# A change to a kernel

A Trainium2 kernel in Tile for eight cores. Each change is traced through the code before it is run; then its result is given, and at the end why.

## The inputs

From the reference program:

~~~python
D_MODEL = 1024
BATCH = 1
SEQ = 256
DEPTH = 1
ATTN_WIDTH = D_MODEL // 2
CONV_WIDTH = D_MODEL - ATTN_WIDTH
HEAD_DIM = 64
N_HEADS = ATTN_WIDTH // HEAD_DIM
CONV_GROUPS = 8
MOBA_BLOCK = 256
MOBA_TOPK = 3
QUERY_CHUNK = 32
CONV_K = 3
D_FF = 256 * math.ceil(8 * D_MODEL / 3 / 256)
IN_COLS = 3 * ATTN_WIDTH + 3 * CONV_WIDTH
RMS_EPS = 1e-6
NEG_BIG = -1e30
kernel_name = "hymba_moba_shortconv_convffn_adaln"
_first_inputs = setup_float32
_narrow_inputs = setup_float32
_drawn_inputs = setup_float32
def setup_float32(seed: int = 0) -> dict:
    key = jax.random.key(0)
    ks = jax.random.split(key, 20)
    f32 = jnp.float32
    def nrm(k, shape, scale):
        return jax.random.normal(k, shape, f32) * scale
    L = DEPTH
    return {
        "x": nrm(ks[0], (BATCH, SEQ, D_MODEL), 1.0),
        "c": nrm(ks[1], (BATCH, D_MODEL), 1.0),
        "w_ada": nrm(ks[2], (L, D_MODEL, 6 * D_MODEL), 0.5 * D_MODEL ** -0.5),
        "b_ada": nrm(ks[3], (L, 6 * D_MODEL), 0.01),
        "g_mix": 1.0 + nrm(ks[4], (L, D_MODEL), 0.02),
        "w_in": nrm(ks[5], (L, D_MODEL, IN_COLS), D_MODEL ** -0.5),
        "conv_w": nrm(ks[6], (L, CONV_K, CONV_WIDTH), CONV_K ** -0.5),
        "conv_b": nrm(ks[7], (L, CONV_WIDTH), 0.01),
        "g_attn_out": 1.0 + nrm(ks[8], (L, ATTN_WIDTH), 0.02),
        "g_conv_out": 1.0 + nrm(ks[9], (L, CONV_WIDTH), 0.02),
        "w_out": nrm(ks[10], (L, D_MODEL, D_MODEL), D_MODEL ** -0.5),
        "g_ffn": 1.0 + nrm(ks[11], (L, D_MODEL), 0.02),
        "w_up": nrm(ks[12], (L, D_MODEL, 2 * D_FF), D_MODEL ** -0.5),
        "ffn_conv_w": nrm(ks[13], (L, CONV_K, 2 * D_FF), CONV_K ** -0.5),
        "ffn_conv_b": nrm(ks[14], (L, 2 * D_FF), 0.01),
        "w_down": nrm(ks[15], (L, D_FF, D_MODEL), D_FF ** -0.5),
        "g_final": 1.0 + nrm(ks[16], (D_MODEL,), 0.02),
    }
def setup_float32(seed=0):
    import zlib
    import numpy as np
    out = dict(_first_inputs(seed))
    spreads = {}
    factors = {'b_ada': 3.99,
     'g_mix': 6.605,
     'conv_b': 64.0,
     'g_attn_out': 25.749,
     'g_conv_out': 25.562,
     'g_ffn': 8.0,
     'ffn_conv_b': 33.066,
     'g_final': 8.289}
    for name, (base, spread) in spreads.items():
        noise = np.random.default_rng([zlib.crc32(name.encode()), seed]).standard_normal(out[name].shape)
        drawn = base * np.exp(spread * noise) if base else spread * noise
        out[name] = __import__('jax').numpy.asarray(drawn.astype(out[name].dtype))
    for name, factor in factors.items():
        out[name] = (out[name] * factor).astype(out[name].dtype)
    return out
def setup_float32(seed=0):
    out = dict(_narrow_inputs(seed))
    wider = {'conv_b': 4.96, 'g_attn_out': 3.53, 'g_conv_out': 3.55, 'g_final': 3.28}
    for name, times in wider.items():
        mean = out[name].mean()
        out[name] = (mean + times * (out[name] - mean)).astype(out[name].dtype)
    return out
def setup_float32(seed=0):
    import zlib
    import numpy as np
    out = dict(_drawn_inputs(seed))
    spreads = {}
    factors = {}
    for name, (base, spread) in spreads.items():
        noise = np.random.default_rng([zlib.crc32(name.encode()), seed]).standard_normal(out[name].shape)
        drawn = base * np.exp(spread * noise) if base else spread * noise
        out[name] = __import__('jax').numpy.asarray(drawn.astype(out[name].dtype))
    for name, factor in factors.items():
        out[name] = (out[name] * factor).astype(out[name].dtype)
    return out
def setup_inputs():
    return {k: jnp.asarray(v).astype(jnp.bfloat16) for k, v in setup_float32(0).items()}
~~~

## The kernel

This version passes the check below. Parts that the changes do not touch are left out, as marked.

~~~python
import concourse.bass as bass
from concourse import mybir
ALL = ("core_a", "core_b", "hbm")
BF = mybir.dt.bfloat16
F32 = mybir.dt.float32
FR = mybir.dt.float32r
OP = mybir.AluOpType
AF = mybir.ActivationFunctionType
AX = mybir.AxisListType
EPS = 1e-6
NEG = -1e30
BIG = 40.0
def input_shard_spec():
    return {
        "c": (None, ALL),
        "w_ada": (None, ALL, None),
        "conv_w": (None, None, ALL),
        "conv_b": (None, ALL),
# ... lines 19 to 25 stand in the diff
    out = outs[0]
    with tc.sbuf_pool(name="sb", bufs=1) as sb, tc.psum_pool(name="ps", bufs=7) as ps:
        _body(tc, nc, ins, out, sb, ps)
def _body(tc, nc, ins, out, sb, ps):
    V, A, G, T, S = nc.vector, nc.scalar, nc.gpsimd, nc.tensor, nc.sync
    def tile(shape, dt, name):
        return sb.tile(shape, dt, name=name)
    def bank(dt=F32):
        n = 512 if dt == F32 else 1024
        return ps.tile([128, n], dt, name="bank", tag="bank")
    def after(later, earlier):
        tc.add_manual_dep(
            later.ins, earlier.ins.name,
            mybir.DependencyInfo(mybir.DependencyClass.Sync, mybir.DependencyReason.DATA),
            reason="load order",
        )
    e1 = tile([128, 8, 16], F32, "e1")
    e1b = tile([128, 8, 24], F32, "e1b")
    e1c = tile([128, 8, 8], F32, "e1c")
# ... lines 45 to 56 stand in the diff
        replica_groups=[list(range(8))],
        shared_outs=[b[:] for b in bufs],
        sems=len(bufs),
    ) as cc:
        with tc.manual_schedule():
            slot = iter(cc.sems)
            def send(dst, src, pattern, kind="repeat", **sizes):
                sem = next(slot)
                kw = {"sizes": sizes} if sizes else {}
                inc = cc.remote_dma_broadcast_einops(
                    dst[:], src, remote_sem=sem, **{kind: pattern}, **kw
                )
                cc.wait_inc(sem, inc, acquire=[dst[:]])
            cT = tile([128, 1], BF, "cT")
            S.dma_start(out=cT[:], in_=ins["c"][0, :].rearrange("(p o) -> p o", o=1))
            A.preload_act_table_set("natural_log_exp_and_others")
            wa1 = tile([128, 2048], BF, "wa1")
            for h in range(2):
                S.dma_start(out=wa1[:, 1024 * h : 1024 * h + 1024],
                            in_=ins["w_ada"][0, :, 1024 * h : 1024 * h + 1024])
            xt = tile([128, 2, 1024], BF, "xt")
            S.dma_start(out=xt[:, 0, :], in_=ins["x"][0, 0:128, :])
            rows = tile([64, 128], BF, "rows")
            S.dma_start(out=rows[0:48, :], in_=ins["b_ada"][0, :].rearrange("(j p) -> j p", p=128))
            S.dma_start(out=rows[48:56, :], in_=ins["g_mix"][0, :].rearrange("(j p) -> j p", p=128))
            S.dma_start(out=rows[56:64, :], in_=ins["g_ffn"][0, :].rearrange("(j p) -> j p", p=128))
            S.dma_start(out=xt[:, 1, :], in_=ins["x"][0, 128:256, :])
            pid = S.partition_id()
            in_v = ins["w_in"][0, :, :].rearrange("(k p) (j c) -> p k j c", p=128, c=512)
            wi = tile([128, 8, 6, 64], BF, "wi")
            def load_wi(slot_j, j):
                return S.dma_start(out=wi[:, :, slot_j, :], in_=in_v[:, :, j, bass.ds(pid * 64, 64)])
            onew = tile([128, 512], BF, "onew")
            V.memset(onew[:], 1.0)
            ones = onew[:, 0:128]
            eps = tile([128, 1], F32, "eps")
            V.memset(eps[:], EPS)
            mhalf = tile([128, 1], F32, "mhalf")
            V.memset(mhalf[:], -0.5)
            o512 = tile([128, 128], BF, "o512")
            V.memset(o512[:], 1.0 / 512)
            o16 = tile([128, 128], BF, "o16")
            V.memset(o16[:], 1.0 / 16)
            o1024 = tile([128, 128], BF, "o1024")
            V.memset(o1024[:], 1.0 / 1024)
# ... lines 102 to 104 left out
            V.tensor_copy(out=pc[hi, 0:2], in_=pcz[hi, :])
            rt = tile([128, 3, 2, 258], BF, "rt")
            frow = tile([8, 384], BF, "frow")
            V.memset(frow[:], 0.0)
            warm = ps.tile([128, 512], F32, name="warm", tag="warm", bufs=1)
            def fill(n):
                for _ in range(n):
                    T.matmul(warm[:], lhsT=ones, rhs=onew[:], start=True, stop=True)
            fill(7)
            gpid = G.partition_id()
            vpid = V.partition_id()
            ident = tile([128, 128], BF, "ident")
            G.affine_select(
                out=ident[:], in_=ones, pattern=[[-1, 128]], compare_op=OP.is_equal,
                fill=0.0, base=0, channel_multiplier=1,
            )
            slopes = tile([128, 8], F32, "slopes")
            for h in range(8):
                G.memset(slopes[:, h : h + 1], 2.0 ** -(h + 1))
            slope = tile([128, 1], F32, "slope")
            G.tensor_copy(out=slope[:], in_=slopes[:, bass.ds(gpid, 1)])
            dist = tile([128, 2, 256], F32, "dist")
            G.iota(dist[:], pattern=[[-128, 2], [1, 256]], base=0, channel_multiplier=-1,
                   allow_small_or_imprecise_dtypes=True)
            fw_v = ins["ffn_conv_w"][0, :, :].rearrange("k (h c) -> k h c", h=2)
            fb_v = ins["ffn_conv_b"][0, :].rearrange("(h c) -> h c", h=2)
            for h in range(2):
                G.dma_start(out=frow[3 * h : 3 * h + 3, 0:352], in_=fw_v[:, h, bass.ds(gpid * 352, 352)])
            G.dma_start(out=frow[6:8, 0:352], in_=fb_v[:, bass.ds(gpid * 352, 352)])
            sc = tile([128, 8], F32, "sc")
            V.tensor_scalar(out=sc[:, 0:1], in0=cT[:], scalar1=-1.0, scalar2=BIG, op0=OP.mult, op1=OP.min)
            A.activation(out=sc[:, 1:2], in_=sc[:, 0:1], func=AF.Exp)
            V.tensor_scalar(out=sc[:, 2:3], in0=sc[:, 1:2], scalar1=1.0, scalar2=None, op0=OP.add)
            V.reciprocal(out=sc[:, 3:4], in_=sc[:, 2:3])
            silc = tile([128, 2], BF, "silc")
            V.tensor_tensor(out=silc[:, 0:1], in0=sc[:, 3:4], in1=cT[:], op=OP.mult)
            V.scalar_tensor_tensor(out=silc[:, 1:2], in0=sc[:, 3:4], scalar=cT[:], in1=silc[:, 0:1],
                                   op0=OP.mult, op1=OP.subtract)
            bias = tile([128, 2, 256], BF, "bias")
            V.tensor_scalar(out=bias[:], in0=dist[:], scalar1=slope[:], scalar2=None, op0=OP.mult)
            def gemv_mm(w, n):
                p = bank()
                for j in range(n):
                    mm = T.matmul(p[:, 2 * j : 2 * j + 2], lhsT=w[:, 128 * j : 128 * j + 128], rhs=silc[:], start=True, stop=True)
                return p, mm
            def gemv_red(name, p, n):
                o = tile([128, n], F32, name)
                V.tensor_reduce(out=o[:], in_=p[:, 0 : 2 * n].rearrange("p (j o) -> p j o", o=2), axis=AX.X, op=OP.add)
                return o
            e1p, e1_ins = gemv_mm(wa1, 16)
            fill(1)
            e1s = gemv_red("e1s", e1p, 16)
            send(e1, e1s[:], "R p f -> S p R f")
            after(load_wi(0, 0), e1_ins)
            load_wi(1, 1)
            load_wi(2, 3)
            load_wi(3, 4)
            load_wi(4, 2)
            load_wi(5, 5)
            cw = tile([128, 5], BF, "cw")
# ... lines 165 to 175 stand in the diff
            wu = tile([128, 8, 2, 352], BF, "wu")
            def load_wu(i):
                k, h = 4 * (i % 2), 1 - i // 2
                return S.dma_start(out=wu[:, k : k + 4, h, :], in_=up_v[:, k : k + 4, h, bass.ds(pid * 352, 352)])
# ... lines 180 to 187 stand in the diff
            )
            fsq = tile([128, 2, 2], F32, "fsq")
            xsq = tile([128, 2, 1024], BF, "xsq")
            rsx = tile([128, 2], F32, "rsx")
            dx = tile([128, 2, 2, 128], BF, "dx")
            xTr = tile([128, 8, 256], FR, "xTr")
            fse = tile([128, 2], F32, "fse")
            def xsq_a(t):
                A.activation(out=xsq[:, t, 0:512], in_=xt[:, t, 0:512], func=AF.Square, accum_out=fsq[:, t, 0:1])
            def xsq_v(t):
                V.scalar_tensor_tensor(out=xsq[:, t, 512:1024], in0=xt[:, t, 512:1024], scalar=1.0, in1=xt[:, t, 512:1024],
                                       op0=OP.mult, op1=OP.mult, accum_out=fsq[:, t, 1:2])
                V.tensor_scalar(out=fse[:, t : t + 1], in0=fsq[:, t, 1:2], scalar1=1.0 / 1024, scalar2=EPS, op0=OP.mult, op1=OP.add)
            def xrs(t):
                A.activation(out=rsx[:, t : t + 1], in_=fsq[:, t, 0:1], func=AF.Ln, scale=1.0 / 1024, bias=fse[:, t : t + 1])
                A.activation(out=rsx[:, t : t + 1], in_=rsx[:, t : t + 1], func=AF.Exp, scale=-0.5)
            def xdiag(t):
                r = rsx[:, t : t + 1]
                V.tensor_scalar(out=dx[:, t, 0, :], in0=ident[:], scalar1=r, scalar2=None, op0=OP.mult)
                V.scalar_tensor_tensor(out=dx[:, t, 1, :], in0=ident[:], scalar=r, in1=dx[:, t, 0, :], op0=OP.mult, op1=OP.subtract)
            pts = {}
            def xtrans(t):
                for g in range(2):
                    p = pts[t, g] = bank()
                    for kk in range(4):
                        k = 4 * g + kk
                        for z in range(2):
                            T.matmul(p[:, 128 * kk : 128 * kk + 128], lhsT=xt[:, t, 128 * k : 128 * k + 128],
                                     rhs=dx[:, t, z, :], start=(z == 0), stop=(z == 1))
            def ev(t, g, eng):
                o = xTr[:, 4 * g : 4 * g + 4, 128 * t : 128 * t + 128]
                i = pts[t, g][:].rearrange("p (k q) -> p k q", q=128)
                (A.copy if eng is A else V.tensor_copy)(out=o, in_=i)
            psm = bank()
            T.matmul(psm[:, 0:64], lhsT=rows[:], rhs=ident[0:64, 0:64], start=True, stop=True)
            smt = tile([128, 64], F32, "smt")
            gmix, gffn = smt[:, 48:56], smt[:, 56:64]
            gm1 = tile([128, 8], F32, "gm1")
            fill(4)
            xsq_a(0)
            xsq_v(0)
            A.copy(out=smt[:], in_=psm[:, 0:64])
# ... lines 230 to 232 left out
            G.tensor_scalar(out=gm1[:], in0=smt[:, 8:16], scalar1=1.0, scalar2=None, op0=OP.add)
            G.tensor_tensor(out=gm1[:], in0=gm1[:], in1=gmix, op=OP.mult)
            m1 = tile([128, 8, 16], F32, "m1")
            G.tensor_tensor(out=m1[:, 0:4, :], in0=e1[:, 0:4, :], in1=e1[:, 4:8, :], op=OP.add)
            G.tensor_tensor(out=m1[:, 0:2, :], in0=m1[:, 0:2, :], in1=m1[:, 2:4, :], op=OP.add)
            G.tensor_tensor(out=m1[:, 0, :], in0=m1[:, 0, :], in1=m1[:, 1, :], op=OP.add)
            A1 = tile([128, 8], F32, "A1")
            G.tensor_tensor(out=A1[:], in0=m1[:, 0, 8:16], in1=gmix, op=OP.mult)
            G.tensor_tensor(out=A1[:], in0=A1[:], in1=gm1[:], op=OP.add)
            sh1 = tile([128, 8], F32, "sh1")
            G.tensor_tensor(out=sh1[:], in0=m1[:, 0, 0:8], in1=smt[:, 0:8], op=OP.add)
            sh1b = tile([128, 8], BF, "sh1b")
            G.tensor_copy(out=sh1b[:], in_=sh1[:])
            xdiag(0)
            xtrans(0)
            xrs(1)
            xdiag(1)
            ev(0, 0, A)
            ev(0, 1, V)
            xtrans(1)
            wsc = tile([128, 8, 128], FR, "wsc")
            hT = tile([128, 8, 256], BF, "hT")
            def scale_w(k, eng):
                i = wi[:, k, 0:2, :].rearrange("p j c -> p (j c)")
                if eng is A:
                    A.activation(out=wsc[:, k, :], in_=i, func=AF.Copy, scale=A1[:, k : k + 1])
                else:
                    eng.tensor_scalar(out=wsc[:, k, :], in0=i, scalar1=A1[:, k : k + 1], scalar2=None, op0=OP.mult)
            def scale_x(k, eng):
                a, b = A1[:, k : k + 1], sh1[:, k : k + 1]
                if eng is A:
                    A.activation(out=hT[:, k, :], in_=xTr[:, k, :], func=AF.Identity, scale=a, bias=b)
                else:
                    eng.tensor_scalar(out=hT[:, k, :], in0=xTr[:, k, :], scalar1=a, scalar2=b, op0=OP.mult, op1=OP.add)
            def stat(name, dst, w, sq, n, eng):
                p = bank()
                T.matmul(p[0:16, 0:n], lhsT=w, rhs=sq, start=True, stop=True)
                o = tile([16, n], BF, name)
                r = (A.copy if eng is A else V.tensor_copy)(out=o[:], in_=p[0:16, 0:n])
                send(dst, o[:], "R p f -> S (R p) f")
                return r
            for k in (0, 1, 7):
                scale_w(k, G)
            scale_w(2, A)
            ev(1, 0, A)
            for k in (5, 6):
                scale_w(k, V)
            ev(1, 1, V)
            for k in (3, 4):
                scale_w(k, A)
            psw = bank()
            swt = tile([128, 1], F32, "swt")
# ... lines 285 to 314 stand in the diff
            sm = tile([128, 2], F32, "sm")
            pe = tile([128, 2, 256], BF, "pe")
            dgs = tile([128, 2, 128], BF, "dgs")
            PT = tile([128, 2, 256], BF, "PT")
            pscore = []
            def score(t):
                n = 128 * (t + 1)
                p = bank()
                T.matmul(p[:, 0:n], lhsT=ident[:], rhs=bias[:, t, 0:n], start=True, stop=False)
                pscore.append(p)
            def score2(t):
                n = 128 * (t + 1)
                T.matmul(pscore[t][:, 0:n], lhsT=qr[:, 128 * t : 128 * t + 128], rhs=kr[:, 0:n], start=False, stop=True)
            def smax(t):
                V.tensor_reduce(out=nm[:, t : t + 1], in_=pscore[t][:, 0 : 128 * (t + 1)], axis=AX.X, op=OP.max, negate=True)
            def sexp(t):
                n = 128 * (t + 1)
                A.activation(out=pe[:, t, 0:n], in_=pscore[t][:, 0:n], func=AF.Exp, bias=nm[:, t : t + 1],
                             accum_out=sm[:, t : t + 1])
            def sdiag(t):
                V.reciprocal(out=sm[:, t : t + 1], in_=sm[:, t : t + 1])
                V.tensor_scalar(out=dgs[:, t, :], in0=ident[:], scalar1=sm[:, t : t + 1], scalar2=None, op0=OP.mult)
            def ptrans(t):
                p = bank()
                for b in range(t + 1):
# ... lines 340 to 348 stand in the diff
            score2(0)
            score2(1)
            smax(0)
            smax(1)
            fct = tile([128, 3, 8], F32, "fct")
            A.copy(out=fct[:].rearrange("p m c -> p (m c)"), in_=pft[:, 0:24])
            sexp(0)
            sexp(1)
            dgc = tile([128, 3, 64], FR, "dgc")
            for k in range(3):
                G.tensor_scalar(out=dgc[hi, k, :], in0=ident[hi, 64:128], scalar1=cf[hi, k : k + 1], scalar2=None, op0=OP.mult)
            dgw = tile([128, 3, 6, 128], BF, "dgw")
            for m in range(3):
                G.tensor_tensor(
                    out=dgw[:, m, :, :], in0=ident[:].unsqueeze(1).to_broadcast([128, 6, 128]),
                    in1=fct[:, m, 0:6].unsqueeze(2).to_broadcast([128, 6, 128]), op=OP.mult)
            puc = bank()
            for k in range(8):
                T.matmul(puc[:, 0:256], lhsT=wi[:, k, 2:4, :].rearrange("p j c -> p (j c)"), rhs=hT[:, k, :],
                         start=(k == 0), stop=(k == 7))
            pv = bank()
            for t in range(2):
                for k in range(8):
                    T.matmul(pv[:, 64 * t : 64 * t + 64], lhsT=hT[:, k, 128 * t : 128 * t + 128], rhs=wi[:, k, 4, :],
                             start=(k == 0), stop=(k == 7))
            sdiag(0)
            sdiag(1)
            ptrans(0)
            vt = tile([128, 2, 64], BF, "vt")
            A.copy(out=vt[:].rearrange("p t d -> p (t d)"), in_=pv[:, 0:128])
            ptrans(1)
            uu = tile([128, 256], F32, "uu")
# ... lines 381 to 387 stand in the diff
                    T.matmul(pbg[hi, 0:256], lhsT=wi[:, k, 5, :], rhs=hT[:, k, :], start=(k == 0), stop=(k == 7))
            bg(range(2))
            pa = bank()
            for t in range(2):
# ... lines 392 to 401 stand in the diff
            e1bs = gemv_red("e1bs", e1bp, 24)
            send(e1b, e1bs[:], "R p f -> S p R f")
            tcc = tile([128, 256], F32, "tcc")
            A.activation(out=tcc[hi, :], in_=pcc[hi, 0:256], func=AF.Identity, bias=cf[hi, 3:4])
            sqa = tile([64, 256], BF, "sqa")
            A.activation(out=sqa[:], in_=pa[lo, 0:256], func=AF.Square)
            yc = tile([128, 256], F32, "yc")
            V.tensor_tensor(out=yc[hi, :], in0=pbg[hi, 0:256], in1=tcc[hi, :], op=OP.mult)
            mixc = tile([128, 256], BF, "mixc")
            V.tensor_scalar(out=mixc[hi, :], in0=yc[hi, :], scalar1=cf[hi, 4:5], scalar2=None, op0=OP.mult)
            send(emc, mixc[hi, :], "R (p s) f -> S (R p) s f", p=16, s=4)
            stat("ssa", esa, o512[lo, 0:16], sqa[:], 256, V)
            sqc = tile([128, 256], BF, "sqc")
            A.activation(out=sqc[hi, :], in_=yc[hi, :], func=AF.Square)
            for t in range(2):
                T.matmul(pft[:, 128 + 128 * t : 256 + 128 * t], lhsT=xo[:, t, :], rhs=ident[:], start=True, stop=True)
            ssc_ins = stat("ssc", esc, o512[hi, 0:16], sqc[hi, :], 256, A)
            xTo = tile([128, 256], F32, "xTo")
# ... lines 420 to 426 stand in the diff
                r = tile([128, nt], F32, name)
                A.activation(out=r[:], in_=p[:, 0:nt], func=AF.Ln, bias=eps[:])
                A.activation(out=r[:], in_=r[:], func=AF.Exp, scale=-0.5)
                return r
            def wout(e, b):
                p = bank()
                for s in range(4):
# ... lines 434 to 455 stand in the diff
            gt1 = tile([128, 1], F32, "gt1")
            V.tensor_copy(out=gt1[:], in_=m2[:, bass.ds(vpid, 1)])
            sh2 = m2[:, 8:16]
            A2 = tile([128, 8], F32, "A2")
# ... lines 460 to 490 stand in the diff
                if eng is A:
                    A.activation(out=h2[:, t, k, 0:128], in_=ex[t][:, k, :], func=AF.Copy, scale=a)
                else:
                    eng.tensor_scalar(out=h2[:, t, k, 0:128], in0=ex[t][:, k, :], scalar1=a, scalar2=None, op0=OP.mult)
            def up(t, m, h):
                n = msz[m]
                r = slice(0, n)
# ... lines 498 to 504 stand in the diff
                    V.tensor_scalar(out=rt[r, m, h, 0:2], in0=p[0:n, 128:129].to_broadcast([n, 2]), scalar1=-1.0, scalar2=None,
                                    op0=OP.mult)
                    V.scalar_tensor_tensor(out=bb[r, m, h : h + 1], in0=p[0:n, 128:129], scalar=fcs[r, m, h : h + 1],
                                           in1=fcb[r, m, h : h + 1], op0=OP.mult, op1=OP.add)
            def conv(t, m):
                n = msz[m]
                r = slice(0, n)
                p = pcv[t, m] = bank()
                for h in (1, 0):
                    for k in range(3):
                        T.matmul(p[0:n, 128 * h : 128 * h + 128], lhsT=dgw[r, m, 3 * h + k, 0:n],
                                 rhs=rt[r, m, h, 128 * t + k : 128 * t + k + 128], start=(k == 0), stop=(k == 2))
            def gate(t, m):
                n = msz[m]
                r = slice(0, n)
                p = pcv[t, m]
                th = tile([128, 128], F32, f"th{t}{m}")
                hg = tile([128, 128], F32, f"hg{t}{m}")
                A.activation(out=hg[r, :], in_=p[0:n, 128:256], func=AF.Identity, scale=0.5, bias=bb[r, m, 1:2])
# ... lines 524 to 546 stand in the diff
            for k in range(8):
# ... lines 548 to 562 stand in the diff
                up(1, m, 1)
            up(0, 0, 0)
            up(0, 1, 0)
            conv(0, 0)
            gate(0, 0)
# ... lines 568 to 620 stand in the diff
~~~

## The check

Each version is built for the chip and then run in the instruction-level simulator with its race detector on. The run must end, and the outputs must be finite and agree with the reference within bounds. A version can fail by a data race, a semaphore race, a deadlock, NaN or inf, wrong values, a read of memory that it has not written, or a refusal by the build. The simulator fills memory that was never written with NaN and refuses most reads of bytes that still belong to an earlier tile. Tile gives a tile its slot at its first write; tiles of one tag take their slots in the order in which the code first writes them, while other ready work may be reordered; a deadlock over slots is found when the kernel is built.

## Change 1, to the kernel above

~~~diff
--- before.py
+++ after.py
@@ -19,7 +19,8 @@
         "g_attn_out": (None, ALL),
         "g_conv_out": (None, ALL),
         "w_out": (None, None, ALL),
-        "w_down": (None, ALL, None),
+        "w_down": (None, None, ALL),
+        "g_final": (ALL,),
     }
 def kernel(tc, ins, outs):
     nc = tc.nc
@@ -45,12 +46,12 @@
     ema = tile([128, 4, 256], BF, "ema")
     emc = tile([128, 4, 256], BF, "emc")
     ex = [tile([128, 8, 128], BF, f"ex{t}") for t in range(2)]
-    ey = [tile([128, 8, 128], BF, f"ey{t}") for t in range(2)]
-    ef = [tile([128, 8, 128], BF, f"ef{t}") for t in range(2)]
+    ef = [tile([128, 8, 65], F32, f"ef{t}") for t in range(2)]
     esa = tile([128, 256], BF, "esa")
     esc = tile([128, 256], BF, "esc")
+    ea = [[tile([n, 8, 128], BF, f"ea{t}{m}") for m, n in enumerate((128, 128, 96))] for t in range(2)]
     esx = [tile([128, 128], BF, f"esx{t}") for t in range(2)]
-    bufs = [e1, e1b, e1c, ema, emc, *ex, *ey, *ef, esa, esc, *esx]
+    bufs = [e1, e1b, e1c, ema, emc, *ex, *ea[0], *ea[1], *ef, esa, esc, *esx]
     msz = [128, 128, 96]
     lo, hi = slice(0, 64), slice(64, 128)
     with tc.collective(
@@ -165,11 +166,11 @@
             S.dma_start(out=cw[hi, 0:3], in_=ins["conv_w"][0, :, :].rearrange("k p -> p k"))
             S.dma_start(out=cw[hi, 3:4], in_=ins["conv_b"][0, :].rearrange("(p o) -> p o", o=1))
             S.dma_start(out=cw[hi, 4:5], in_=ins["g_conv_out"][0, :].rearrange("(p o) -> p o", o=1))
+            ga = tile([64, 1], BF, "ga")
+            S.dma_start(out=ga[:], in_=ins["g_attn_out"][0, :].rearrange("(p o) -> p o", o=1))
             wa2 = tile([128, 4096], BF, "wa2")
             S.dma_start(out=wa2[:, 0:1536], in_=ins["w_ada"][0, :, 2048:3584])
             S.dma_start(out=wa2[:, 1536:3072], in_=ins["w_ada"][0, :, 3584:5120])
-            ga = tile([64, 1], BF, "ga")
-            S.dma_start(out=ga[:], in_=ins["g_attn_out"][0, :].rearrange("(p o) -> p o", o=1))
             wo = tile([128, 2, 4, 128], BF, "wo")
             S.dma_start(out=wo[:], in_=ins["w_out"][0, :, :].rearrange("(b p s) c -> p b s c", b=2, s=4))
             up_v = ins["w_up"][0, :, :].rearrange("(k p) (h c) -> p k h c", p=128, h=2)
@@ -180,8 +181,9 @@
             load_wu(0)
             load_wu(1)
             S.dma_start(out=wa2[:, 3072:4096], in_=ins["w_ada"][0, :, 5120:6144])
-            wd = tile([128, 3, 1024], BF, "wd")
-            grow = tile([8, 128], BF, "grow")
+            wd = tile([128, 8, 2, 128], BF, "wd")
+            wd2 = tile([96, 8, 128], BF, "wd2")
+            grow = tile([128, 128], BF, "grow")
             G.affine_select(
                 out=bias[:], in_=bias[:], pattern=[[128, 2], [-1, 256]], compare_op=OP.is_ge,
                 fill=NEG, base=0, channel_multiplier=1,
@@ -285,30 +287,25 @@
             for k in range(8):
                 T.matmul(psw[:, 0:1], lhsT=wi[:, k, 0:2, :].rearrange("p j c -> p (j c)"), rhs=sh1b[:, k : k + 1],
                          start=(k == 0), stop=(k == 7))
-            pqk = [bank(), bank()]
-            for t in range(2):
-                for n, k in enumerate((2, 0, 1, 3, 7, 5, 6, 4)):
-                    T.matmul(pqk[t][:, 0:128], lhsT=wsc[:, k, :], rhs=xTr[:, k, 128 * t : 128 * t + 128],
-                             start=(n == 0), stop=(n == 7))
+            pqk = bank()
+            for n, k in enumerate((2, 0, 1, 3, 7, 5, 6, 4)):
+                T.matmul(pqk[:, 0:256], lhsT=wsc[:, k, :], rhs=xTr[:, k, :], start=(n == 0), stop=(n == 7))
             qr = tile([64, 256], FR, "qr")
             kr = tile([64, 256], FR, "kr")
-            def qk(t):
-                tok = slice(128 * t, 128 * t + 128)
-                V.tensor_scalar(out=qr[:, tok], in0=pqk[t][lo, 0:128], scalar1=swt[lo, :], scalar2=0.125, op0=OP.add, op1=OP.mult)
-                A.activation(out=kr[:, tok], in_=pqk[t][hi, 0:128], func=AF.Identity, bias=swt[hi, :])
             for k in (5, 6, 7):
                 scale_x(k, G)
             A.copy(out=swt[:], in_=psw[:, 0:1])
             scale_x(0, A)
             cf = tile([128, 5], F32, "cf")
             gaf = tile([64, 1], F32, "gaf")
-            qk(0)
             scale_x(3, V)
-            qk(1)
+            V.tensor_scalar(out=qr[:], in0=pqk[lo, 0:256], scalar1=swt[lo, :], scalar2=0.125, op0=OP.add, op1=OP.mult)
+            V.tensor_scalar(out=kr[:], in0=pqk[hi, 0:256], scalar1=swt[hi, :], scalar2=None, op0=OP.add)
             scale_x(1, A)
+            scale_x(2, A)
+            V.tensor_copy(out=cf[hi, :], in_=cw[hi, :])
+            V.tensor_copy(out=gaf[:], in_=ga[:])
             scale_x(4, V)
-            V.tensor_copy(out=cf[hi, :], in_=cw[hi, :])
-            scale_x(2, V)
             xo = tile([128, 2, 128], BF, "xo")
             G.tensor_copy(out=xo[:], in_=xt[:, :, bass.ds(gpid * 128, 128)])
             nm = tile([128, 2], F32, "nm")
@@ -340,9 +337,11 @@
                     T.matmul(p[:, 128 * b : 128 * b + 128], lhsT=pe[:, t, 128 * b : 128 * b + 128], rhs=dgs[:, t, :],
                              start=True, stop=True)
                 (V.tensor_copy if t else A.copy)(out=PT[:, t, 0 : 128 * (t + 1)], in_=p[:, 0 : 128 * (t + 1)])
+            def chan(m):
+                return bass.ds(m, 128, 2) if m < 2 else slice(256, 384)
             pft = bank()
             for m in range(3):
-                T.matmul(pft[:, 8 * m : 8 * m + 8], lhsT=frow[:, 128 * m : 128 * m + 128], rhs=ident[0:8, 0:8],
+                T.matmul(pft[:, 8 * m : 8 * m + 8], lhsT=frow[:, chan(m)], rhs=ident[0:8, 0:8],
                          start=True, stop=True)
             score(0)
             score(1)
@@ -381,7 +380,6 @@
             A.copy(out=uu[hi, :], in_=puc[lo, 0:256])
             e1bp, _ = gemv_mm(wa2, 24)
             V.tensor_tensor(out=pc[hi, 2:258], in0=puc[hi, 0:256], in1=uu[hi, :], op=OP.mult)
-            V.tensor_copy(out=gaf[:], in_=ga[:])
             pbg = bank()
             def bg(ks):
                 for k in ks:
@@ -392,10 +390,12 @@
                 for b in range(t + 1):
                     T.matmul(pa[0:64, 128 * t : 128 * t + 128], lhsT=vt[:, b, :], rhs=PT[:, t, 128 * b : 128 * b + 128],
                              start=(b == 0), stop=(b == t))
+            bg(range(2, 6))
             pcc = bank()
             for k in range(3):
                 T.matmul(pcc[hi, 0:256], lhsT=dgc[hi, k, :], rhs=pc[hi, k : k + 256], start=(k == 0), stop=(k == 2))
-            bg(range(2, 8))
+            bg(range(6, 8))
+            fill(2)
             mixa = tile([64, 256], BF, "mixa")
             V.tensor_scalar(out=mixa[:], in0=pa[lo, 0:256], scalar1=gaf[:], scalar2=None, op0=OP.mult)
             send(ema, mixa[:], "R (p s) f -> S (R p) s f", p=16, s=4)
@@ -420,7 +420,6 @@
             A.copy(out=xTo[:], in_=pft[:, 128:384])
             after(load_wu(2), ssc_ins)
             load_wu(3)
-            S.dma_start(out=grow[:], in_=ins["g_final"][:].rearrange("(q f) -> q f", f=128))
             def rs_rows(name, e, nt):
                 p = bank()
                 T.matmul(p[:, 0:nt], lhsT=o16[:], rhs=e[:], start=True, stop=True)
@@ -434,22 +433,18 @@
                     T.matmul(p[:, 0:256], lhsT=wo[:, b, s, :], rhs=e[:, s, :], start=(s == 0), stop=(s == 3))
                 return p
             pwa = wout(ema, 0)
-            rsa = rs_rows("rsa", esa, 256)
-            rsc = rs_rows("rsc", esc, 256)
+            pst = bank()
+            T.matmul(pst[:, 0:256], lhsT=o16[:], rhs=esa[:], start=True, stop=True)
+            T.matmul(pst[:, 256:512], lhsT=o16[:], rhs=esc[:], start=True, stop=True)
             pwc = wout(emc, 1)
-            blk = tile([128, 128], F32, "blk")
-            G.memset(blk[:], 1.0 / 1024)
-            bv = blk[:].rearrange("p (a b) -> p a b", b=8)
-            G.affine_select(out=bv, in_=bv, pattern=[[-8, 16], [0, 8]], compare_op=OP.is_ge, fill=0.0, base=0,
-                            channel_multiplier=1)
-            G.affine_select(out=bv, in_=bv, pattern=[[8, 16], [0, 8]], compare_op=OP.is_ge, fill=0.0, base=7,
-                            channel_multiplier=-1)
-            rep8 = tile([8, 16, 8], BF, "rep8")
-            G.tensor_copy(out=rep8[:], in_=ident[0:8, 0:8].unsqueeze(1).to_broadcast([8, 16, 8]))
+            rsm = tile([128, 2, 256], F32, "rsm")
+            pst_v = pst[:].rearrange("p (b t) -> p b t", b=2)
+            for t in range(2):
+                tok = slice(128 * t, 128 * t + 128)
+                A.activation(out=rsm[:, :, tok], in_=pst_v[:, :, tok], func=AF.Ln, bias=eps[:])
+                A.activation(out=rsm[:, :, tok], in_=rsm[:, :, tok], func=AF.Exp, scale=-0.5)
             e1cp, _ = gemv_mm(wa2[:, 3072:4096], 8)
-            e1cs = gemv_red("e1cs", e1cp, 8)
-            fill(6)
-            send(e1c, e1cs[:], "R p f -> S p R f")
+            fill(4)
             m2 = tile([128, 24], F32, "m2")
             V.tensor_reduce(out=m2[:], in_=e1b[:].rearrange("p r c -> p c r"), axis=AX.X, op=OP.add)
             V.tensor_tensor(out=m2[:], in0=m2[:], in1=smt[:, 16:40], op=OP.add)
@@ -460,31 +455,38 @@
             V.scalar_tensor_tensor(out=A2[:], in0=m2[:, 16:24], scalar=1.0, in1=gffn, op0=OP.add, op1=OP.mult)
             h2 = tile([128, 2, 8, 130], BF, "h2")
             G.tensor_copy(out=h2[:, 0, :, 128:129], in_=sh2.unsqueeze(2))
+            x1 = []
+            for t in range(2):
+                tok = slice(128 * t, 128 * t + 128)
+                ta = tile([128, 128], F32, f"ta{t}")
+                V.scalar_tensor_tensor(out=ta[:], in0=pwa[:, tok], scalar=gt1[:], in1=rsm[:, 0, tok], op0=OP.mult, op1=OP.mult)
+                tcv = tile([128, 128], F32, f"tcv{t}")
+                V.scalar_tensor_tensor(out=tcv[:], in0=pwc[:, tok], scalar=gt1[:], in1=rsm[:, 1, tok], op0=OP.mult, op1=OP.mult)
+                V.tensor_tensor(out=ta[:], in0=ta[:], in1=xTo[:, tok], op=OP.add)
+                x1.append(tile([128, 128], BF, f"x1{t}"))
+                V.tensor_tensor(out=x1[t][:], in0=tcv[:], in1=ta[:], op=OP.add)
+                send(ex[t], x1[t][:], "R p f -> S p R f")
+                sq = tile([128, 128], BF, f"sqx{t}")
+                A.activation(out=sq[:], in_=x1[t][:], func=AF.Square)
+                ssx_ins = stat(f"ssx{t}", esx[t], o1024[:, 0:16], sq[:], 128, A)
+                fill(2)
+            e1cs = gemv_red("e1cs", e1cp, 8)
+            send(e1c, e1cs[:], "R p f -> S p R f")
+            wd_v = ins["w_down"][0, :, :].rearrange("(r q) c -> r q c", r=8)
+            wd_dma = S.dma_start(out=wd[:].rearrange("p r s c -> p r (s c)"),
+                                 in_=wd_v[:, 0:256, :].rearrange("r (p s) c -> p r (s c)", s=2))
+            after(wd_dma, ssx_ins)
+            S.dma_start(out=wd2[:], in_=wd_v[:, 256:352, :].rearrange("r p c -> p r c"))
+            S.dma_start(out=grow[:], in_=ins["g_final"][:].partition_broadcast(128))
             bb = tile([128, 3, 2], F32, "bb")
             fcb = tile([128, 3, 2], F32, "fcb")
-            V.tensor_copy(out=fcb[:], in_=fct[:, :, 6:8])
-            V.tensor_scalar(out=fcb[:, :, 1:2], in0=fcb[:, :, 1:2], scalar1=0.5, scalar2=None, op0=OP.mult)
+            G.tensor_copy(out=fcb[:], in_=fct[:, :, 6:8])
+            G.tensor_scalar(out=fcb[:, :, 1:2], in0=fcb[:, :, 1:2], scalar1=0.5, scalar2=None, op0=OP.mult)
             fcs = tile([128, 3, 2], F32, "fcs")
-            V.tensor_reduce(out=fcs[:], in_=fct[:, :, 0:6].rearrange("p m (h k) -> p m h k", k=3), axis=AX.X, op=OP.add)
-            V.tensor_scalar(out=fcs[:, :, 1:2], in0=fcs[:, :, 1:2], scalar1=0.5, scalar2=None, op0=OP.mult)
-            ta = tile([128, 256], F32, "ta")
-            V.scalar_tensor_tensor(out=ta[:], in0=pwa[:, 0:256], scalar=gt1[:], in1=rsa[:], op0=OP.mult, op1=OP.mult)
-            for t in range(2):
-                tok = slice(128 * t, 128 * t + 128)
-                tcv = tile([128, 128], F32, f"tcv{t}")
-                V.scalar_tensor_tensor(out=tcv[:], in0=pwc[:, tok], scalar=gt1[:], in1=rsc[:, tok], op0=OP.mult, op1=OP.mult)
-                V.tensor_tensor(out=ta[:, tok], in0=ta[:, tok], in1=xTo[:, tok], op=OP.add)
-                x1 = tile([128, 128], BF, f"x1{t}")
-                x1_ins = V.tensor_tensor(out=x1[:], in0=tcv[:], in1=ta[:, tok], op=OP.add)
-                send(ex[t], x1[:], "R p f -> S p R f")
-                sq = tile([128, 128], BF, f"sqx{t}")
-                A.activation(out=sq[:], in_=x1[:], func=AF.Square)
-                ssx_ins = stat(f"ssx{t}", esx[t], o1024[:, 0:16], sq[:], 128, A)
-                fill(3)
-            wd_dma = S.dma_start(out=wd[:, 0:2, :], in_=ins["w_down"][0, 0:256, :].rearrange("(m p) c -> p m c", p=128))
-            after(wd_dma, ssx_ins)
-            S.dma_start(out=wd[0:96, 2, :], in_=ins["w_down"][0, 256:352, :])
-            act = tile([128, 3, 256], BF, "act")
+            fc6 = fct[:, :, 0:6].rearrange("p m (h k) -> p m h k", k=3)
+            G.tensor_tensor(out=fcs[:], in0=fc6[:, :, :, 0], in1=fc6[:, :, :, 1], op=OP.add)
+            G.tensor_tensor(out=fcs[:], in0=fcs[:], in1=fc6[:, :, :, 2], op=OP.add)
+            G.tensor_scalar(out=fcs[:, :, 1:2], in0=fcs[:, :, 1:2], scalar1=0.5, scalar2=None, op0=OP.mult)
             pcv, rs2 = {}, {}
             def mod2(t, k, eng):
                 a = A2[:, k : k + 1]
@@ -498,7 +500,7 @@
                 p = bank()
                 w = 129 - t
                 for k in range(8):
-                    T.matmul(p[0:n, 0:w], lhsT=wu[:, k, h, 128 * m : 128 * m + n], rhs=h2[:, t, k, 0:w],
+                    T.matmul(p[0:n, 0:w], lhsT=wu[:, k, h, chan(m) if m < 2 else slice(256, 352)], rhs=h2[:, t, k, 0:w],
                              start=(k == 0), stop=(k == 7))
                 V.tensor_tensor(out=rt[r, m, h, 2 + 128 * t : 130 + 128 * t], in0=p[0:n, 0:128], in1=rs2[t][r, :], op=OP.mult)
                 if t == 0:
@@ -524,23 +526,36 @@
                 A.activation(out=th[r, :], in_=p[0:n, 128:256], func=AF.Tanh, scale=0.5, bias=bb[r, m, 1:2])
                 V.scalar_tensor_tensor(out=hg[r, :], in0=p[0:n, 0:128], scalar=bb[r, m, 0:1], in1=hg[r, :],
                                        op0=OP.add, op1=OP.mult)
-                V.scalar_tensor_tensor(out=act[r, m, 128 * t : 128 * t + 128], in0=th[r, :], scalar=1.0, in1=hg[r, :],
-                                       op0=OP.add, op1=OP.mult)
+                act = tile([128, 128], BF, f"act{t}{m}")
+                V.scalar_tensor_tensor(out=act[r, :], in0=th[r, :], scalar=1.0, in1=hg[r, :], op0=OP.add, op1=OP.mult)
+                send(ea[t][m], act[r, :], "R p f -> S p R f")
             py = {}
-            def down(t, ms):
+            def down(t, m):
+                if m == 0:
+                    py[t] = bank()
+                for r in range(8):
+                    T.matmul(py[t][:, 0:128], lhsT=ea[t][m][:, r, :], rhs=wd[:, r, m, :] if m < 2 else wd2[:, r, :],
+                             start=(m == 0 and r == 0), stop=(m == 2 and r == 7))
+            def final(t):
                 tok = slice(128 * t, 128 * t + 128)
-                if ms[0] == 0:
-                    py[t] = [bank(), bank()]
-                for m in ms:
-                    n = msz[m]
-                    for c in range(2):
-                        T.matmul(py[t][c][:], lhsT=act[0:n, m, tok], rhs=wd[0:n, m, 512 * c : 512 * c + 512],
-                                 start=(m == 0), stop=(m == 2))
-                if ms[-1] == 2:
-                    yp = tile([128, 1024], BF, f"yp{t}")
-                    V.tensor_copy(out=yp[:, 0:512], in_=py[t][0][:])
-                    A.copy(out=yp[:, 512:1024], in_=py[t][1][:])
-                    send(ey[t], yp[:], "R (S t) (q f) -> S (t q) R f", "rearrange", t=16, q=8)
+                x2 = tile([128, 128], F32, f"x2{t}")
+                V.tensor_tensor(out=x2[:], in0=py[t][:, 0:128], in1=gr[:, 0:128], op=OP.mult)
+                V.tensor_tensor(out=x2[:], in0=x2[:], in1=gr[:, 128 + 128 * t : 256 + 128 * t], op=OP.add)
+                fo = tile([128, 65], F32, f"fo{t}")
+                sj = tile([128, 128], BF, f"sj{t}")
+                A.activation(out=sj[:], in_=x2[:], func=AF.Square, accum_out=fo[:, 64:65])
+                V.tensor_tensor(out=fo[:, 0:64].bitcast(BF), in0=x2[:], in1=grow[:], op=OP.mult)
+                send(ef[t], fo[:], "R p f -> S p R f")
+            def finish(t):
+                st = tile([128, 2], F32, f"st{t}")
+                V.tensor_reduce(out=st[:, 0:1], in_=ef[t][:, :, 64:65].rearrange("p r o -> p (r o)"),
+                                axis=AX.X, op=OP.add)
+                A.activation(out=st[:, 1:2], in_=st[:, 0:1], func=AF.Ln, scale=1.0 / 1024, bias=eps[:])
+                A.activation(out=st[:, 1:2], in_=st[:, 1:2], func=AF.Exp, scale=-0.5)
+                o = tile([128, 8, 128], BF, f"o{t}")
+                V.tensor_scalar(out=o[:, 0:5, :], in0=ef[t][:, 0:5, 0:64].bitcast(BF), scalar1=st[:, 1:2], scalar2=None, op0=OP.mult)
+                A.activation(out=o[:, 5:8, :], in_=ef[t][:, 5:8, 0:64].bitcast(BF), func=AF.Copy, scale=st[:, 1:2])
+                S.dma_start(out=out[0, 128 * t : 128 * t + 128, :], in_=o[:].rearrange("p r f -> p (r f)"))
             for k in range(8):
                 mod2(0, k, A if k in (2, 5) else V)
             rs2[0] = rs_rows("rs20", esx[0], 128)
@@ -548,15 +563,6 @@
                 mod2(1, k, G if k > 4 else V)
             for m in range(3):
                 up(0, m, 1)
-            m3 = tile([128, 8], F32, "m3")
-            V.tensor_reduce(out=m3[:], in_=e1c[:].rearrange("p r c -> p c r"), axis=AX.X, op=OP.add)
-            V.tensor_tensor(out=m3[:], in0=m3[:], in1=smt[:, 40:48], op=OP.add)
-            xs = []
-            for t in range(2):
-                xs.append(tile([128, 16, 8], BF, f"xs{t}"))
-                G.tensor_copy(out=xs[t][:], in_=ex[t][:, :, bass.ds(gpid * 16, 16)].rearrange("p k t -> p t k"))
-            g2r = tile([128, 16, 8], BF, "g2r")
-            G.tensor_copy(out=g2r[:], in_=m3[:].unsqueeze(1).to_broadcast([128, 16, 8]))
             rs2[1] = rs_rows("rs21", esx[1], 128)
             A.preload_act_table_set("exp_and_others")
             for m in range(3):
@@ -568,53 +574,36 @@
             up(0, 2, 0)
             conv(0, 1)
             gate(0, 1)
+            m3 = tile([128, 8], F32, "m3")
+            V.tensor_reduce(out=m3[:], in_=e1c[:].rearrange("p r c -> p c r"), axis=AX.X, op=OP.add)
+            V.tensor_tensor(out=m3[:], in0=m3[:], in1=smt[:, 40:48], op=OP.add)
+            g2b = tile([128, 128], BF, "g2b")
+            V.tensor_copy(out=g2b[:], in_=m3[:, bass.ds(vpid, 1)].to_broadcast([128, 128]))
             pgg = bank()
-            T.matmul(pgg[:, 0:128], lhsT=g2r[:].rearrange("p t q -> p (t q)"), rhs=ident[:], start=True, stop=True)
-            T.matmul(pgg[:, 128:256], lhsT=rep8[:].rearrange("p t q -> p (t q)"), rhs=grow[:], start=True, stop=True)
+            T.matmul(pgg[:, 0:128], lhsT=g2b[:], rhs=ident[:], start=True, stop=True)
             for t in range(2):
-                T.matmul(pgg[:, 256 + 128 * t : 384 + 128 * t], lhsT=xs[t][:].rearrange("p t k -> p (t k)"), rhs=ident[:],
-                         start=True, stop=True)
-            ggf = tile([128, 512], F32, "ggf")
-            A.copy(out=ggf[:], in_=pgg[:])
-            xres = ggf[:, 256:512]
+                T.matmul(pgg[:, 128 + 128 * t : 256 + 128 * t], lhsT=x1[t][:], rhs=ident[:], start=True, stop=True)
+            gr = tile([128, 384], F32, "gr")
+            A.copy(out=gr[:], in_=pgg[:, 0:384])
             up(1, 0, 0)
             conv(0, 2)
             gate(0, 2)
             up(1, 1, 0)
             conv(1, 0)
             gate(1, 0)
+            down(0, 0)
             up(1, 2, 0)
             conv(1, 1)
             gate(1, 1)
-            down(0, (0, 1))
+            down(0, 1)
             conv(1, 2)
             gate(1, 2)
-            down(0, (2,))
-            down(1, (0, 1, 2))
             A.preload_act_table_set("natural_log_exp_and_others")
-            for t in range(2):
-                px = bank()
-                for r in range(8):
-                    T.matmul(px[:, 0:128], lhsT=ident[:], rhs=ey[t][:, r, :], start=(r == 0), stop=(r == 7))
-                x2 = tile([128, 128], F32, f"x2{t}")
-                V.tensor_tensor(out=x2[:], in0=px[:, 0:128], in1=ggf[:, 0:128], op=OP.mult)
-                V.tensor_tensor(out=x2[:], in0=x2[:], in1=xres[:, 128 * t : 128 * t + 128], op=OP.add)
-                sj = tile([128, 128], BF, f"sj{t}")
-                fs = tile([128, 1], F32, f"fs{t}")
-                V.scalar_tensor_tensor(out=sj[:], in0=x2[:], scalar=1.0, in1=x2[:], op0=OP.mult, op1=OP.mult, accum_out=fs[:])
-                pf = bank()
-                T.matmul(pf[:, 0:1], lhsT=blk[:], rhs=fs[:], start=True, stop=True)
-                fr = tile([128, 1], F32, f"fr{t}")
-                if t == 0:
-                    V.tensor_scalar(out=fr[:], in0=pf[:, 0:1], scalar1=EPS, scalar2=None, op0=OP.add)
-                    G.tensor_tensor(out=fr[:], in0=fr[:], in1=mhalf[:], op=OP.pow)
-                else:
-                    A.activation(out=fr[:], in_=pf[:, 0:1], func=AF.Ln, bias=eps[:])
-                    A.activation(out=fr[:], in_=fr[:], func=AF.Exp, scale=-0.5)
-                fo = tile([128, 128], BF, f"fo{t}")
-                fo_ins = V.scalar_tensor_tensor(out=fo[:], in0=x2[:], scalar=fr[:], in1=ggf[:, 128:256], op0=OP.mult, op1=OP.mult)
-                send(ef[t], fo[:], "R (t q) f -> S (R t) q f", t=16, q=8)
-            for t in range(2):
-                st = S.dma_start(out=out[0, 128 * t : 128 * t + 128, :], in_=ef[t][:].rearrange("p q f -> p (q f)"))
-                if t == 0:
-                    after(st, fo_ins)
+            down(0, 2)
+            final(0)
+            down(1, 0)
+            down(1, 1)
+            finish(0)
+            down(1, 2)
+            final(1)
+            finish(1)
~~~

### Trace

1. The hunks in order.
 - Shards: `w_down` by columns; `g_final` sharded.
 - Buffers: `ey` goes, `ef` becomes [128,8,65] F32, six `ea` tiles join `bufs`.
 - `ga` load moves ahead of `wa2`.
 - `wd` and `grow` reshaped; `wd2` is new.
 - `pqk` becomes one bank; `kr` moves to V; `scale_x(2)` to A; `gaf` copy earlier.
 - `chan(m)` with step 2 on `frow`, later on `wu`.
 - `bg` split 2..5 and 6..7 around `pcc`; `fill(2)`.
 - `pst` and `rsm` replace `rsa`, `rsc`; `blk`, `rep8` go; the e1c reduction and send move after the x1 loop.
 - `fcb`, `fcs` go to G; x1 kept in a list.
 - `act` per (t, m) is sent; `down` is rewritten per (t, m); `final`, `finish` are new; the tail is reordered.

2. Do semaphores and sends match? `bufs` holds e1, e1b, e1c, ema, emc (5), ex (2), ea (6), ef (2), esa, esc (2), esx (2): 19. The sends run e1, e1b, ema, emc, ssa, ssc, then ex0, ssx0, ex1, ssx1, e1c, then six from `gate` and two from `final`: 19. Each `next(slot)` has its own semaphore, and each destination is sent once. The iterator order is the same on every core. No increment can serve another wait.

3. Does any core wait for a send placed behind that wait? `send(ea[0][0])` follows `gate(0, 0)`; its first reader, `down(0, 0)`, follows `gate(1, 0)`. `down(1, 2)` follows `gate(1, 2)`. `finish(0)` follows `final(0)`. `send(e1c, ...)` precedes `m3`. All cores run one order, and every send depends on earlier work only, so even a wait standing directly after its send makes no cycle.

4. Column weights: 2816 / 8 = 352 = q. `wd[p, r, s, c]` takes row 352r + 2p + s, because `"r (p s) c -> p r (s c)"` splits 256 rows with s=2. Both merged pairs are contiguous (128 columns per row). `chan(0)` gives channels 0, 2, ..., 254; `chan(1)` gives 1, 3, ..., 255. Partition p therefore holds channel 2p+m, and `wd[:, r, m, :]` pairs with it. For m=2, `slice(256, 352)` pairs with `wd2` row 352r+256+p. `frow[:, chan(m)]` uses the same order, so `fct`, `dgw`, `fcs` and `fcb` follow. The last index, 255, is below 352 and 384. `frow` columns 352..383 were zeroed. The permutation is consistent.

5. `down`: `lhsT=ea[t][m][:, r, :]` has K=128 or 96 channels and M=128 tokens; the rhs has 128 own output columns. 24 matmuls accumulate into `py[t][:, 0:128]`, start at m=0, r=0 and stop at m=2, r=7. Between the calls other banks are started. The Trainium skill's PSUM page says a `first_mm` clears only its own bank and quadrants, and `py[t]` owns its bank. The sum survives.

6. Does `act` for m=2 leave unread bytes? `act[r, :]` writes partitions 0..95 and exactly these are sent; `ea` for m=2 has 96 partitions and `wd2` 96. All rows read are written.

7. Final values. `g2b` broadcasts own column `vpid` of `m3` along the free axis; multiplied by the identity it gives g2[q] on every token row. `x1[t]` as lhsT against `ident` gives [token, own channel]. `gr[:, 0:128]` and `gr[:, 128 + 128 * t : 256 + 128 * t]` match these positions, with `pgg[:, 0:384]` fully written. `m3` uses chunk 40:48, the sixth adaLN part, as before. `grow` is the 128-entry shard copied to all partitions, aligned with own channels. `gr` is assigned before `final(0)` is called.

8. Packing: 64 floats hold 128 bf16, column 64 the fp32 square sum. `fo` is written whole (V 0:64, A 64:65) before the send. On arrival `ef[t][:, 0:5, 0:64].bitcast(BF)` reads rows of 128 bf16 at a row step of 130 bf16, with a unit inner step. The sum over r at column 64, scaled by 1/1024 plus eps, is the mean square over 1024. V writes o rows 0..4 and A rows 5..7, all eight. Output columns r*128+f are in order. Two bf16 roundings remain, a small error.

9. Normalisers: two matmuls with `start=True` share `pst`. The second clears bits and not data, and the first group is complete, so columns 0:256 stand. Both loop trips read `pst_v[:, :, tok]` and write all 512 columns of `rsm` before the x1 loop reads `rsm[:, 0, tok]` and `rsm[:, 1, tok]`.

10. Bank slots: seven plus `warm`. In the x1 loop pwa, pst, pwc, e1cp and one stat bank are live, perhaps two: six. At `pcc`: pft, e1bp, pbg, pa, pcc, five. In the tail py[0], an `up` bank, conv banks, pgg: under seven, since each `up` and `gate` reads its bank before the next needs it. `py[1]` begins at `down(1, 0)` after `final(0)` has read py[0] in program order. `pqk` uses one bank fewer than before. No slot cycle appears.

11. `pqk`: 256 fp32 columns are 1 KiB, inside a bank. V reads `pqk[lo]` then `pqk[hi]`, both on one engine, so two readers do not collide. Is the input at partition 64 with output at 0 legal on V? The in0 is PSUM and the only SBUF input is `swt[hi, :]`, so the two-SBUF-input hang rule is not met; starts 64 and 0 are quadrant starts. `swt` is copied by A before. `qr` and `kr` are whole before `score2`.

12. G work: `fcb`, `fcs` read `fct`, an SBUF tile written by A; G never touches PSUM here. Adding three slices of `fc6` equals the former reduction over k. The h=1 halving is kept. `bb` in `up` reads both later.

13. `bg` covers k 2..5 then 6..7 with start at 0 and stop at 7; `pcc` is another bank. `gaf` is copied before `mixa`, after the `ga` load. `scale_x` covers 5, 6, 7, 0, 3, 1, 2, 4: all eight. Removed names `rsa`, `blk`, `ggf`, `x1_ins` have no printed remaining use; `mhalf` is merely unread.

14. Tables: Tanh gates finish before the preload of `natural_log_exp_and_others`; then Square, Ln, Exp, Copy run. Per partition, `ea` adds 12 KiB; removing `ey`, `yp`, `ggf`, `blk` returns about 10.5 KiB while `o`, `gr`, `wd2` add about 7.5. Growth is small.

15. Forecast: every suspicion closes. The riskiest new access is the bitcast read of `ef` beside its fp32 column, closed by `fo` being written in both parts before `send(ef[t], fo[:], ...)`. What remains is builder acceptance of the strided bitcast, the 65-wide send and `partition_broadcast`, on which the Trainium skill does not say. The version should pass.

Verdict before the run: it passes the check (chance of passing: 81 in 100).

### Result

The version passed the check.

## Why change 1 passed

A near version produced NaN or inf:

~~~text
concourse.bass_interp.WorkerFailure: Worker process crashed during simulation: 1 (exit code 1), 3 (exit code 1), 7 (exit code 1)
Worker 1 raised bass_rust.NonfiniteError: fo0_919 has 1 nan elements, 0.006009615384615385%
(The other workers' errors are in this exception's `raised`, and on stderr.)
~~~

From that version to this one:

~~~diff
--- before.py
+++ after.py
@@ -47,5 +47,5 @@
     emc = tile([128, 4, 256], BF, "emc")
     ex = [tile([128, 8, 128], BF, f"ex{t}") for t in range(2)]
-    ef = [tile([128, 8, 130], BF, f"ef{t}") for t in range(2)]
+    ef = [tile([128, 8, 65], F32, f"ef{t}") for t in range(2)]
     esa = tile([128, 256], BF, "esa")
     esc = tile([128, 256], BF, "esc")
@@ -542,18 +542,18 @@
                 V.tensor_tensor(out=x2[:], in0=py[t][:, 0:128], in1=gr[:, 0:128], op=OP.mult)
                 V.tensor_tensor(out=x2[:], in0=x2[:], in1=gr[:, 128 + 128 * t : 256 + 128 * t], op=OP.add)
-                fo = tile([128, 130], BF, f"fo{t}")
+                fo = tile([128, 65], F32, f"fo{t}")
                 sj = tile([128, 128], BF, f"sj{t}")
-                A.activation(out=sj[:], in_=x2[:], func=AF.Square, accum_out=fo[:, 128:130].bitcast(F32))
-                V.tensor_tensor(out=fo[:, 0:128], in0=x2[:], in1=grow[:], op=OP.mult)
+                A.activation(out=sj[:], in_=x2[:], func=AF.Square, accum_out=fo[:, 64:65])
+                V.tensor_tensor(out=fo[:, 0:64].bitcast(BF), in0=x2[:], in1=grow[:], op=OP.mult)
                 send(ef[t], fo[:], "R p f -> S p R f")
             def finish(t):
                 st = tile([128, 2], F32, f"st{t}")
-                V.tensor_reduce(out=st[:, 0:1], in_=ef[t][:, :, 128:130].bitcast(F32).rearrange("p r o -> p (r o)"),
+                V.tensor_reduce(out=st[:, 0:1], in_=ef[t][:, :, 64:65].rearrange("p r o -> p (r o)"),
                                 axis=AX.X, op=OP.add)
                 A.activation(out=st[:, 1:2], in_=st[:, 0:1], func=AF.Ln, scale=1.0 / 1024, bias=eps[:])
                 A.activation(out=st[:, 1:2], in_=st[:, 1:2], func=AF.Exp, scale=-0.5)
                 o = tile([128, 8, 128], BF, f"o{t}")
-                V.tensor_scalar(out=o[:, 0:5, :], in0=ef[t][:, 0:5, 0:128], scalar1=st[:, 1:2], scalar2=None, op0=OP.mult)
-                A.activation(out=o[:, 5:8, :], in_=ef[t][:, 5:8, 0:128], func=AF.Copy, scale=st[:, 1:2])
+                V.tensor_scalar(out=o[:, 0:5, :], in0=ef[t][:, 0:5, 0:64].bitcast(BF), scalar1=st[:, 1:2], scalar2=None, op0=OP.mult)
+                A.activation(out=o[:, 5:8, :], in_=ef[t][:, 5:8, 0:64].bitcast(BF), func=AF.Copy, scale=st[:, 1:2])
                 S.dma_start(out=out[0, 128 * t : 128 * t + 128, :], in_=o[:].rearrange("p r f -> p (r f)"))
             for k in range(8):
~~~

The easiest place to break was the packed buffer that carries 128 bf16 products and one fp32 square sum per partition. The deciding rule is the simulator's: it tests the elements that most instructions and DMAs read, this send's source among them, for finiteness in the dtype of the view through which they are read, and `send(ef[t], fo[:], ...)` takes no bitcast, so there the view has the tile's declared dtype.

In the near version `fo = tile([128, 130], BF, ...)` took its sum through `accum_out=fo[:, 128:130].bitcast(F32)`. The low 16 bits of an fp32 sum are arbitrary mantissa bits. Read as bf16 they are a NaN when the eight exponent bits are all ones and the mantissa is not zero. The message's count fits that: the tile has 128 × 130 = 16640 bf16 elements, and one of them is 0.006009615384615385%. The passing version computes the same products and sums and differs only in the container, so the values themselves are finite, and the NaN in `fo0_919` was the low half-word of one sum. Workers 3 and 7 also crashed; their errors are not printed.

Here `fo = tile([128, 65], F32, f"fo{t}")` declares the container as fp32. The sum is checked as the fp32 it is. Each of the other 64 words packs two bf16 products from `fo[:, 0:64].bitcast(BF)`. Its exponent is that of the upper bf16, so finite products give a finite word. `ef` is read as fp32 in column 64 and through a bf16 bitcast in columns 0:64, so the received copy is safe too. The bytes moved are equal, 260 per partition. The near version on a chip: not run.

The trace in hindsight. The forecast was right, and no recounted number is false. Step 2 gives two sends in the wrong order: in the code `send(ema, ...)` stands before `send(e1b, ...)`. Its count and its conclusion hold, because each send takes its own semaphore in the same order on every core. The trace came near the deciding place in step 8 but did not reach the cause. Steps 8 and 15 tested layout, coverage and arithmetic, not whether every element is finite in the dtype of the view that reads it. Step 15 rests on "`fo` being written in both parts"; that is true, yet the near version also wrote both parts and produced NaN, so the line that protects is the F32 declaration.

Recounted and holding: 19 buffers against 19 sends, row step 130 bf16, 12 KiB for `ea`, about 10.5 KiB returned.

The pass settles step 15's open doubts: the strided bitcast, the 65-wide send and `partition_broadcast` are accepted by the build.

To carry over. When a change packs values of two dtypes into one tile, check that every element is finite in the dtype of each view that reads it: fp32 words read through a bf16 view can show NaN in their low halves, while pairs of finite bf16 read through an fp32 view cannot.
